# A change to a kernel

A Trainium2 kernel in Tile. Each change is traced through the code before it is run; then its result is given, and at the end why.

## The inputs

From the reference program:

~~~python
D_MODEL = 1024
BATCH = 1
SEQ = 256
DEPTH = 2
CHUNK = 64
Q_BLOCK = 128
N_A_LAYERS = (DEPTH + 1) // 2
N_B_LAYERS = DEPTH - N_A_LAYERS
A_HEADS = 16
A_HEAD_DIM = D_MODEL // A_HEADS
B_HEADS = 16
NOPE_DIM = 64
ROPE_DIM = 32
V_DIM = 64
Q_RANK = 768
KV_RANK = 256
ROPE_THETA = 10000.0
N_EXPERTS = 16
N_GROUPS = 4
EXPERTS_PER_GROUP = N_EXPERTS // N_GROUPS
GROUP_SCORE_TOP = 2
TOP_K = 2
D_EXPERT = 512
EPS = 1e-6
DEPTH_2 = 4
N_MIXERS = 3
N_RET = (DEPTH_2 + 2) // 3
N_MOBA = (DEPTH_2 + 1) // 3
N_DIFF = DEPTH_2 // 3
RET_HEADS = 4
RET_DK = D_MODEL // RET_HEADS
RET_DV = 2 * RET_DK
RET_CHUNK = 128
ROPE_BASE = 10000.0
ATTN_HEADS = 16
HEAD_DIM = D_MODEL // ATTN_HEADS
MOBA_BLOCK = 256
MOBA_TOPK = 3
MOBA_Q_CHUNK = 16
DIFF_HEADS = ATTN_HEADS // 2
DIFF_V_DIM = 2 * HEAD_DIM
ATTN_Q_BLOCK = 128
REL_BUCKETS = 32
REL_MAX_EXACT = REL_BUCKETS // 2
REL_MAX_DISTANCE = 1024
D_FF = 4 * D_MODEL
NEG = -1e30
_drawn_inputs = setup_inputs
def setup_inputs(seed=0):
    out = dict(first_inputs(seed))
    for name, value in second_inputs(seed + 1).items():
        if name != "x":
            out[name + "_2"] = value
    return out
def setup_inputs(seed=0):
    import zlib
    import numpy as np
    out = dict(_drawn_inputs(seed))
    spreads = {}
    factors = {'b_norm_g': 8.0,
     'b_q_norm_g': 8.0,
     'moba_q_norm_2': 8.0,
     'moba_k_norm_2': 8.0,
     'diff_q_norm_2': 8.0,
     'diff_k_norm_2': 8.0,
     'diff_subln_2': 22.395}
    for name, (base, spread) in spreads.items():
        noise = np.random.default_rng([zlib.crc32(name.encode()), seed]).standard_normal(out[name].shape)
        drawn = base * np.exp(spread * noise) if base else spread * noise
        out[name] = __import__('jax').numpy.asarray(drawn.astype(out[name].dtype))
    for name, factor in factors.items():
        out[name] = (out[name] * factor).astype(out[name].dtype)
    return out
~~~

## The kernel

This version passes the check below. Parts that the changes do not touch are left out, as marked.

~~~python
import math
from contextlib import ExitStack, contextmanager, nullcontext
import numpy as np
import concourse.bass as bass
import concourse.tile as tile
from concourse import mybir
from concourse._compat import with_exitstack
F32 = mybir.dt.float32
F32R = mybir.dt.float32r
BF = mybir.dt.bfloat16
I32 = mybir.dt.int32
AF = mybir.ActivationFunctionType
OP = mybir.AluOpType
AX = mybir.AxisListType
PSUM = bass.MemoryType.PSUM
D = 1024
S = 256
NT = S // 128
# ... lines 19 to 21 left out
RAW = 5
BOTH = (True, True)
HM = 3
# ... lines 25 to 40 stand in the diff
    ident = np.eye(128, dtype=f)
    inv = f(10000.0) ** (-np.arange(0, 256, 2, dtype=f) / f(256))
    ang = (np.arange(S, dtype=f)[:, None] * inv[None, :].astype(f)).astype(f)
# ... lines 44 to 72 left out
    return {"ident": ident, "ret": ret, "first": first, "narrow": narrow,
            "sel": sel.reshape(16, 2048)}
class Net:
    def __init__(self, ctx, tc, I, C, out):
        self.ctx, self.tc, self.nc, self.I, self.out = ctx, tc, tc.nc, I, out
        nc = self.nc
# ... lines 79 to 85 stand in the diff
        self.raw = e(tc.tile_pool(name="raw", bufs=RAW))
        self.hl = e(tc.tile_pool(name="hl", bufs=HL))
        self.part = UNIT // 2
        self.hp = e(tc.tile_pool(name="hp", bufs=1))
        self.cm = e(tc.tile_pool(name="cm", bufs=2))
        self.sm = e(tc.tile_pool(name="sm", bufs=3))
        self.c = self.one.tile([128, 8], F32, name="c")
        nc.sync.dma_start(self.c, I["c"].rearrange("b (k p) -> p (b k)", p=128))
        self.ident = self.one.tile([128, 128], F32, name="ident")
        nc.sync.dma_start(self.ident, C["ident"])
        self.C = C
        self.x = self.one.tile([128, NT, D], F32, name="x")
        self.r = self.one.tile([128, NT], F32, name="rx")
        self.diag = self.one.tile([128, NT, 128], F32, name="diag")
        self.jk = e(tc.tile_pool(name="jk", bufs=1))
        self.pending = None
    def bank(self, tag):
        return self.ps.tile([128, 512], F32, name="%s__%s_" % (tag, self.ph), tag=tag, bufs=self.banks[tag])
    def pacc(self):
        return self.bank("acc")
    def ppj(self):
        return self.bank("pj")
    def pat(self):
        return self.bank("at")
    def psc(self):
        return self.bank("sc")
    def load(self, ap, k, n):
        raw = self.raw.tile([128, UNIT], F32, name="raw", tag="raw")
# ... lines 114 to 120 stand in the diff
        r = self.load(ap, k, n).rearrange("p k n -> p (k n)")
        wh, wl = [], []
        step = max(1, self.part // n)
        for k0 in range(0, k, step):
            m = min(step, k - k0)
# ... lines 126 to 137 stand in the diff
        return wh, wl
    def rows(self, w, k0, kn, c0, cn):
        return w[k0 * 128:(k0 + kn) * 128, c0:c0 + cn].rearrange("(k p) n -> p k n", p=128)
    def tok_mm(self, ps, hT, tok, unit, kn, k0, first, last):
# ... lines 142 to 144 left out
        t = slice(tok * 128, tok * 128 + 128)
        for k in range(kn):
            mm(ps, hi[:, k0 + k, t], wh[k], start=first and k == 0, stop=False)
            mm(ps, hi[:, k0 + k, t], wl[k], start=False, stop=False)
            mm(ps, lo[:, k0 + k, t], wh[k], start=False, stop=last and k == kn - 1)
    def feat_mm(self, ps, hT, unit, kn, c0, cn=128):
# ... lines 151 to 153 left out
        c = slice(c0, c0 + cn)
# ... lines 155 to 158 left out
    def acc_mm(self, acc, aT, units, first, last):
# ... lines 160 to 162 left out
        for tok in range(NT):
# ... lines 164 to 174 left out
    def to_T(self, src, dst, k0, tok, n=4, gain=None, diag=None):
        nc = self.nc
        hi, lo = dst
        ps = self.pat()
# ... lines 179 to 185 left out
            t = self.cm.tile([128, 512], F32, name="xg", tag="xg")[:, :n * 128].rearrange("p (k t) -> p k t", k=n)
# ... lines 187 to 200 left out
    def phase(self, name, **banks):
        self.ph = name.replace("_", "")
        self.banks = banks or dict(acc=4, pj=2, at=2)
        with self.tc.tile_pool(name=name, bufs=2, reuse_waits="tile") as p, \
                self.tc.tile_pool(name=name + "_ps", bufs=1, space=PSUM, reuse_waits="tile") as ps:
# ... lines 206 to 210 left out
        self.nc.scalar.dma_start(g, bass.AP(tensor=ap_row.tensor, offset=ap_row.offset, ap=[[0, 128], [1, n]]))
        return g
    def rsqrt(self, v, n):
# ... lines 214 to 221 left out
        cols = [slice(i, i + 1) for i in range(n)] if n <= 2 else []
# ... lines 223 to 230 left out
    def rstd(self, srcs, n):
        nc = self.nc
        c = len(srcs)
        m = max(len(s) for s in srcs)
        ss = self.sm.tile([128, c, m], F32, name="ss", tag="ss%d_%d" % (c, m))
        for i, pieces in enumerate(srcs):
# ... lines 237 to 243 stand in the diff
        else:
            nc.vector.tensor_scalar(v, ss[:, :, 0], EPS, None, op0=OP.add)
        return self.rsqrt(v, c)
    def prenorm(self, gain):
        x = self.x
        hT = self.new_hT()
        diag = self.pending
        if diag is not None:
            g = self.sm.tile([128, 8], F32, name="gfg", tag="gfg")
            self.nc.vector.tensor_tensor(g, gain, self.column("final_norm_g", 0), OP.mult)
            gain = g
        for tok in range(NT):
            for half in range(2):
                self.to_T(x[:, tok, half * 512:half * 512 + 512], hT, half * 4, tok, gain=gain[:, half * 4:half * 4 + 4],
                          diag=None if diag is None else diag[:, tok, :])
        if diag is not None:
            self.final_norm()
        r = self.rstd([[x[:, tok, 0:512], x[:, tok, 512:1024]] for tok in range(NT)], D)
        return hT, r
    def add_x(self, acc, scale=None):
        nc, x = self.nc, self.x
        for tok in range(NT):
            for half in range(2):
                xs = x[:, tok, half * 512:half * 512 + 512]
                if scale is None:
                    i = nc.vector.tensor_tensor(xs, acc[tok][half], xs, OP.add)
# ... lines 270 to 276 stand in the diff
        done = 0
        for g in range(n):
            aTs[g] = mix(g, *cur)
            if g + 1 < n:
                cur = proj(g + 1)
            last = g - lag if g + 1 < n else n - 2
            while done <= last:
# ... lines 284 to 286 left out
    def heads(self, proj, mix, wo, gate=None):
# ... lines 288 to 290 left out
        def add(xs, ps, g):
            if gate is not None:
# ... lines 293 to 299 stand in the diff
            if g < 3:
                cur = proj(g + 1)
            self.spare()
        if gate is not None:
            gate = self.gate(gate)
        for j in range(4):
            u = self.unit(self.rows(wo, 0, 6, j * 256, 256), 6, 256)
# ... lines 307 to 309 left out
            c = slice(j * 256, j * 256 + 256)
            add(x[:, :, c], ps.rearrange("p (t n) -> p t n", t=NT),
                None if gate is None else gate[:, None, c].to_broadcast([128, NT, 256]))
            self.spare()
        if gate is not None:
            warm = self.sm.tile([128, 1], F32, name="warm", tag="warm")
            nc.scalar.activation(warm, aT[0][:, 7, S - 1:S].bitcast(F32), AF.Sigmoid)
        wh, wl = self.unit(self.rows(wo, 6, 2, 0, 1024), 2, 1024)
        for tok in range(NT):
            for half in range(2):
                c = slice(half * 512, half * 512 + 512)
# ... lines 321 to 329 left out
    def _mlp(self, i):
# ... lines 331 to 335 left out
        acc = self.new_acc()
        def up(c):
            aT = self.new_aT()
            for j in range(2):
# ... lines 340 to 347 left out
                nc.scalar.copy(h, rl)
                nc.vector.tensor_tensor(aT[1][:, 2 * j:2 * j + 2, :].rearrange("p k t -> p (k t)"), rl,
                                        h.bitcast(F32), OP.subtract)
            return aT
        def down(c, aT):
            us = [self.unit(self.rows(wd, c * 4 + 2 * j, 2, 0, 1024), 2, 1024) for j in range(2)]
            self.acc_mm(acc, aT, us, c == 0, c == 7)
        def up_tok():
            aT = self.new_aT()
            us = [self.unit(self.rows(wu, 0, 8, j * 256, 256), 8, 256) for j in range(2)]
# ... lines 358 to 365 left out
            return aT
        prev = up_tok()
# ... lines 368 to 373 stand in the diff
        with self.phase("ret%d" % i):
            self._retention(i, j)
    def _retention(self, i, j):
# ... lines 377 to 381 left out
        hT, r = self.prenorm(self.column("norm1_2", i * D))
        w, wo = self.I["ret_w_in_2"][j], self.I["ret_w_out_2"][j]
        acc = self.new_acc()
        def rotary(c0):
            u = self.unit(self.rows(w, 0, 8, c0, 256), 8, 256)
# ... lines 387 to 393 left out
            nc.vector.tensor_tensor(a, pv, cos[:, None, :].to_broadcast([128, 2, S]), OP.mult)
            nc.vector.tensor_tensor(b, pv, sin[:, None, :].to_broadcast([128, 2, S]), OP.mult)
# ... lines 396 to 398 left out
        def proj(h):
            v = self.wk.tile([128, NT, 512], F32, name="rv", tag="rv")
            g = self.wk.tile([128, NT, 512], F32, name="rg", tag="rg")
            for kind, c0 in (("v", 2048 + h * 512), ("g", 4096 + h * 512)):
                us = [self.unit(self.rows(w, 4 * m, 4, c0, 512), 4, 512) for m in range(2)]
                pss = [self.ppj() for _ in range(NT)]
                for tok in range(NT):
# ... lines 406 to 409 left out
                    else:
                        nc.scalar.activation(g[:, tok], pss[tok], AF.Silu, scale=r[:, tok:tok + 1])
# ... lines 412 to 414 left out
        def mix(h, q, k, v, g):
            ps = self.pat()
# ... lines 417 to 426 left out
            for tok in range(NT):
                po = self.pat()
                nc.tensor.matmul(po, sd[:, tok * 128:tok * 128 + 128], v[:, 0], start=True, stop=tok == 0)
                if tok:
                    nc.tensor.matmul(po, sd[:, 256:384], v[:, 1], start=False, stop=True)
# ... lines 432 to 441 stand in the diff
                og = self.wk.tile([128, 512], F32, name="og", tag="og")
                nc.vector.scalar_tensor_tensor(og, po, rr, g[:, tok], op0=OP.mult, op1=OP.mult)
                self.to_T(og, aT, 0, tok)
            return aT
        def out(h, aT):
            us = [self.unit(self.rows(wo, h * 4 + 2 * m, 2, 0, 1024), 2, 1024) for m in range(2)]
            self.acc_mm(acc, aT, us, h == 0, h == 3)
        self.pipeline(proj, mix, out)
        self.add_x(acc)
    def probs(self, q, k, bias, qb, scale=1.0):
# ... lines 452 to 482 left out
    def attend(self, q, k, v, bias, qb, scale=1.0):
# ... lines 484 to 492 left out
        po = self.pat()
        for (h, kb, _), t in zip(blocks, pT):
            nc.tensor.matmul(po[:, h * 64:h * 64 + 64], t, v(kb, h), start=kb == 0, stop=kb == nb - 1)
        nc.vector.tensor_tensor(o.rearrange("p (h d) -> p h d", d=64),
                                po[:, :256].rearrange("p (h d) -> p h d", d=64),
                                rs.rearrange("p m s -> p (m s)")[:, :, None].to_broadcast([128, 4, 64]), OP.mult)
        return o
    def make_bias(self):
        nc = self.nc
        n = self.mods.tile([32, 768], F32, name="narrow", tag="gate", bufs=1)
        nc.scalar.dma_start(n, self.C["narrow"][:, 0:768])
        self.dist = nc.dram_tensor("bias_by_distance", (16, 384), F32, kind="Internal").ap()
        self.bias = nc.dram_tensor("bias_rows", (16, 128, 385), F32, kind="Internal").ap()
        rb = self.wk.tile([32, 16], F32, name="rb", tag="rb")
        nc.scalar.dma_start(rb, self.I["rel_bias_2"])
        ps = self.pat()
        nc.tensor.matmul(ps[:16, :384], rb, n[:, 0:384], start=True, stop=True)
# ... lines 510 to 521 stand in the diff
                                            ap=[[384, 128], [128 * 385, 4], [1, 256]]))
        return t
    def head_gain(self, ap, factor):
# ... lines 525 to 534 left out
    def _attn_layer(self, i, kind):
# ... lines 536 to 555 left out
        def proj(g):
# ... lines 557 to 559 left out
            bias = self.load_bias(g)
            ss = self.sm.tile([128, NT, 8], F32, name="qss", tag="qss")
            pss = []
            for tok in range(NT):
# ... lines 564 to 566 left out
                sq = self.wk.tile([128, 512], F32, name="sq", tag="sq")
# ... lines 568 to 593 left out
        def mix(g, aT, qT, kT, v, bias):
# ... lines 595 to 600 left out
            for qb in range(NT):
                nb = qb + 1
                if diff:
# ... lines 604 to 611 left out
                    po = self.pat()
# ... lines 613 to 616 left out
                    ss = self.sm.tile([128, 2], F32, name="dss", tag="dss")
                    for dh in range(2):
                        junk = self.jk.tile([128, 512], F32, name="junk", tag="junk")
                        nc.scalar.activation(junk[:, :128], po[:, dh * 128:dh * 128 + 128], AF.Square,
                                             accum_out=ss[:, dh:dh + 1])
# ... lines 622 to 631 left out
    def prepare(self):
        nc, I = self.nc, self.I
        nc.scalar.activation(self.c, self.c, AF.Silu)
        rows = self.mods.tile([128, 1024], F32, name="vrows", tag="gate", bufs=1)[:, 0:256].rearrange("p (j q) -> p j q", j=2)
        at = 0
        self.col = {}
        for j, names in enumerate((("b_mod", "kv_b_mod"),
# ... lines 639 to 641 left out
            for name in names:
                v = I[name]
                n = v.shape[0] * (v.shape[1] if len(v.shape) > 1 else 1) // 128
                v = v.rearrange("l (j q) -> (l j) q", q=128) if len(v.shape) > 1 else v.rearrange("(j q) -> j q", q=128)
                nc.sync.dma_start(rows[at:at + n, j, :], v)
                self.col[name] = j, at
                at += n
            self.col[j] = at
        self.cols = self.one.tile([128, 2, 128], F32, name="vcols", tag="vcols")
        ps = self.pat()
        for j in range(2):
            n = self.col[j]
            nc.tensor.transpose(ps[:, j * 128:j * 128 + n], rows[0:n, j, :], self.ident[0:n, 0:n])
            nc.vector.tensor_copy(self.cols[:, j, 0:n], ps[:, j * 128:j * 128 + n])
        f = self.b1.tile([128, 641], F32, name="first", tag="first")
        nc.scalar.dma_start(f, self.C["first"])
        self.tri, self.stri, self.causal, self.chunk = [f[:, k * 128:k * 128 + 128] for k in range(4)]
        self.slot, self.fold, self.slotp = f[:, 512:576], f[:, 576:640], f[:, 640:641]
        self.identb = self.b1.tile([16, 16], BF, name="identb", tag="identb")
# ... lines 661 to 666 stand in the diff
        nc.scalar.dma_start(pi, I["positions"].rearrange("b (t p) -> p (b t)", p=128))
        pf = self.b1.tile([128, NT], F32, name="pf", tag="pf")
        nc.vector.tensor_copy(pf, pi)
        inv = self.b1.tile([128, 16], F32, name="inv", tag="inv")
        nc.scalar.dma_start(inv, bass.AP(tensor=self.C["narrow"].tensor, offset=self.C["narrow"].offset + 768,
                                         ap=[[0, 128], [1, 16]]))
        ang = self.b1.tile([128, NT, 16], F32, name="ang", tag="ang")
        n = self.b1.tile([128, NT, 16], F32, name="angn", tag="angn")
# ... lines 675 to 678 left out
        nc.vector.tensor_scalar(n, n, big, None, op0=OP.subtract)
# ... lines 680 to 684 left out
        s = self.b1.tile([128, NT, 16], F32, name="hs", tag="hs")
        nc.scalar.activation(s, ang, AF.Sin, scale=0.5)
# ... lines 687 to 689 left out
        self.rc = self.b1.tile([128, NT, 2, 16], F32, name="rc", tag="rc")
        self.rsn = self.b1.tile([128, NT, 2, 16], F32, name="rsn", tag="rsn")
# ... lines 692 to 695 left out
    def column(self, name, k0, n=8):
        j, at = self.col[name]
        return self.cols[:, j, at + k0 // 128:at + k0 // 128 + n]
    def mod(self, w, c0, bias, gain=None):
        nc = self.nc
        self.nmod += 1
# ... lines 702 to 731 stand in the diff
        nc = self.nc
        self.finish()
        ps = self.pat()
        nc.tensor.transpose(ps[0:8, 0:128], col, self.ident)
        row = self.cm.tile([128, 512], F32, name="xg", tag="xg")[0:8, 0:128]
        nc.vector.tensor_copy(row, ps[0:8, 0:128])
        g = self.mods.tile([128, D], F32, name="gate", tag="gate", bufs=1)
        for half in range(2):
            ps = self.pat()
            for k in range(4):
                kk = half * 4 + k
                nc.tensor.matmul(ps[:, k * 128:k * 128 + 128], self.ident[0:8, kk:kk + 1].to_broadcast([8, 128]), row,
# ... lines 744 to 749 stand in the diff
        for _ in range(len(self.queue) if n is None else min(n, len(self.queue))):
            self.queue.pop(0)()
        if not self.queue:
            self.finish()
    def split_mod(self, hi, lo, ps, A, SH, k, both=False):
        nc = self.nc
        t = self.mods.tile([128, S], F32, name="hm", tag="hm", bufs=HM)
        if len(hi.shape) == 3:
            t = t.rearrange("p (a b) -> p a b", a=hi.shape[1])
        nc.scalar.activation(hi, ps, AF.Identity, bias=SH[:, k:k + 1], scale=A[:, k:k + 1])
        if both:
            nc.scalar.activation(t, ps, AF.Identity, bias=SH[:, k:k + 1], scale=A[:, k:k + 1])
        else:
            nc.vector.tensor_scalar(t, ps, A[:, k:k + 1], SH[:, k:k + 1], op0=OP.mult, op1=OP.add)
        nc.vector.tensor_tensor(lo, t, hi.bitcast(F32), OP.subtract)
    def norm_x(self):
        nc, x = self.nc, self.x
# ... lines 767 to 773 stand in the diff
        hT = hT or self.new_hT()
        banks = [] if banks is None else banks
        for k0 in range(0, 8, 2):
            if len(banks) <= k0 // 2:
                ps = self.pat()
                banks.append(ps)
                for k in range(2):
                    for tok in range(NT):
                        nc.tensor.matmul(ps[:, k * 256 + tok * 128:k * 256 + tok * 128 + 128],
                                         x[:, tok, (k0 + k) * 128:(k0 + k) * 128 + 128], diag[:, tok, :],
                                         start=True, stop=True)
            ps = banks[k0 // 2]
            for k in range(2):
# ... lines 787 to 800 stand in the diff
    def _forgetting(self, A, SH, G):
        nc, I = self.nc, self.I
# ... lines 803 to 805 left out
        nc.scalar.dma_start(wf, self.rows(w, 0, 8, 3072, 16))
# ... lines 807 to 809 left out
        nc.vector.tensor_tensor(both, self.ident[0:48, 0:16], self.ident[0:48, 32:48], OP.add)
        lf = self.wk.tile([128, NT, 48], F32, name="lf", tag="lf", bufs=1)
        nc.vector.memset(lf, 0.0)
        def forget():
            ws = self.wk.tile([128, 8, 32], F32R, name="ws", tag="ws", bufs=1)
            nc.scalar.copy(ws[:, :, 0:16], wf)
            nc.vector.tensor_tensor(ws[:, :, 16:32], wf, ws[:, :, 0:16].bitcast(F32), OP.subtract)
            ps = self.pat()
# ... lines 818 to 821 left out
            zt = self.cm.tile([128, 512], F32, name="xg", tag="xg")[0:32, 0:S]
# ... lines 823 to 844 left out
        def decay(g):
            b0 = self.wk.tile([128, 4, 128], F32, name="b0", tag="b0")
            b1 = self.wk.tile([128, 4, S], F32, name="b1", tag="b1")
# ... lines 848 to 898 left out
    def latent(self, kvA, kvSH, A, SH, G):
        with self.tc.tile_pool(name="lat", bufs=1, reuse_waits="tile") as keep:
# ... lines 901 to 914 left out
        for tok in range(NT):
# ... lines 916 to 931 left out
        for tok in range(NT):
# ... lines 933 to 939 left out
        ps = self.ppj()
        for tok in range(NT):
# ... lines 942 to 945 left out
        for tok in range(NT):
# ... lines 947 to 949 left out
    def _latent_heads(self, cqT, ckvT, rq, rkv, kr, G):
# ... lines 951 to 955 left out
        def proj(g):
# ... lines 957 to 960 left out
            def finish(src, dst, tok):
                pt = self.pat()
                for h in range(4):
                    nc.tensor.transpose(pt[0:96, h * 128:h * 128 + 128], src[:, h, :], self.ident)
                nc.scalar.copy(dst[:, :, tok * 128:tok * 128 + 128],
                               pt[0:96, :].rearrange("p (h t) -> p h t", h=4))
# ... lines 967 to 996 left out
    CAP = 64
# ... lines 998 to 1001 left out
        for tok in range(NT):
# ... lines 1003 to 1010 left out
        for tok in range(NT):
# ... lines 1012 to 1014 left out
        for tok in range(NT):
# ... lines 1016 to 1027 left out
                    xn = self.cm.tile([128, 512], F32, name="xg", tag="xg")
# ... lines 1029 to 1063 left out
    def router(self, layer, A, SH):
# ... lines 1065 to 1069 left out
        nc.scalar.dma_start(rb, bass.AP(tensor=v.tensor, offset=v.offset, ap=[[0, 128], [1, 16]]))
        rwA = self.b1.tile([128, 8, 16], F32, name="rwA", tag="rwA")
        nc.vector.tensor_tensor(rwA, rw, A[:, :, None].to_broadcast([128, 8, 16]), OP.mult)
        rsh = self.b1.tile([128, 16], F32, name="rsh", tag="rsh")
        ps = self.pat()
        for k in range(8):
            nc.tensor.matmul(ps[:, 0:16], SH[:, k:k + 1].to_broadcast([128, 128]), rw[:, k, :], start=k == 0, stop=k == 7)
        nc.vector.tensor_copy(rsh, ps[:, 0:16])
        AS = self.b1.tile([128, 2, 8], F32, name="AS", tag="AS%d" % layer)
        ps, pc = self.pat(), self.pat()
        row = self.cm.tile([128, 512], F32, name="xg", tag="xg")[0:8, 0:256]
        for j, v in enumerate((A, SH)):
            nc.tensor.transpose(ps[0:8, j * 128:j * 128 + 128], v, self.ident)
        nc.vector.tensor_copy(row, ps[0:8, 0:256])
        for j in range(2):
            for q in range(4):
                for k in range(4):
                    nc.tensor.matmul(pc[32 * q:32 * q + 32, j * 8 + k * 2:j * 8 + k * 2 + 2],
                                     row[:, j * 128:j * 128 + 128].rearrange("c (p k) -> c k p", k=4)[:, k, :],
                                     self.ident[0:8, 0:8].rearrange("c (m q) -> c q m", m=2)[:, q, :], start=True, stop=True)
        nc.vector.tensor_copy(AS.rearrange("p j (m k) -> p j k m", m=2), pc[:, 0:16].rearrange("p (j k m) -> p j k m", j=2, m=2))
        return rwA, rb, rsh, AS
    def moe(self, layer, G, router):
# ... lines 1093 to 1104 stand in the diff
        r = self.rstd([[x[:, tok, 0:512], x[:, tok, 512:1024]] for tok in range(NT)], D)
        outer = self.wk
        pre = ExitStack()
        self.wk = pre.enter_context(self.tc.tile_pool(name="moe_route", bufs=2, reuse_waits="tile"))
        wg, wu, wd = I["exp_w_gate"][layer], I["exp_w_up"][layer], I["exp_w_down"][layer]
        top, comb_ = self.route(outer, r, hh, hl, *router)
        gA, gSH = router[3][:, 0], router[3][:, 1]
        top = top.rearrange("p (t g) i -> p t (g i)", t=NT)
        ps = self.pat()
        nc.tensor.matmul(ps[:, 0:16], self.stri, top[:, 0, :], start=True, stop=True)
        nc.tensor.matmul(ps[:, 16:32], self.stri, top[:, 1, :], start=True, stop=False)
        nc.tensor.matmul(ps[:, 16:32], self.ones, top[:, 0, :], start=False, stop=True)
        for tok in range(NT):
            nc.tensor.matmul(ps[0:1, 32:48], self.ones[:, 0:1], top[:, tok, :], start=tok == 0, stop=tok == 1)
        comb = outer.tile([128, NT, 16], F32, name="combk", tag="combk", bufs=1)
        nc.vector.tensor_copy(comb, comb_)
        most = self.sm.tile([1, 1], I32, name="most", tag="most", bufs=2)
        nc.vector.tensor_reduce(most, ps[0:1, 32:48], AX.X, OP.max)
# ... lines 1123 to 1125 left out
        over = self.sm.tile([128, NT, 16], F32, name="over", tag="over", bufs=1)
        nc.vector.scalar_tensor_tensor(over, pos, float(CAP) + 0.5, comb, op0=OP.is_gt, op1=OP.mult)
        ps = self.pat()
        for tok in range(NT):
# ... lines 1130 to 1133 left out
        self.wk = outer
        mm = nc.tensor.matmul
        def gather(g, bank=self.pat):
            oh = self.wk.tile([128, NT, 4, CAP], F32R, name="oh", tag="oh", bufs=1)
            xg = self.wk.tile([128, 8, 4, CAP], F32, name="xgt", tag="xgt")
            back = self.wk.tile([128, 4, S], F32R, name="back", tag="back")
            cs = self.wk.tile([128, 4], F32, name="cs", tag="cs")
# ... lines 1141 to 1195 left out
        def up(e, res):
            xg = sent[e // 4][0]
# ... lines 1198 to 1207 left out
            nc.scalar.copy(t.rearrange("c (j k p) -> c j k p", j=2, k=2), ps.rearrange("c (j p k) -> c j k p", j=2, k=2))
            res.append(t)
            yield
        def act(gu):
            ps = self.pat()
            pv = ps.rearrange("p (f j c) -> p f j c", j=2, f=4)
            for f in range(4):
                nc.tensor.transpose(ps[:, f * 128:f * 128 + 128], gu[:, f * 128:f * 128 + 128], self.ident)
# ... lines 1216 to 1219 left out
        def down(e, sg):
            ps = self.pat()
            ws = fetch(near(wd[e], 0, 2), 2, 1024) + fetch(near(wd[e], 2, 2), 2, 1024)
            for f in range(4):
                for half in range(2):
                    mm(ps[half * CAP:half * CAP + CAP, :], sg[:, f, :], ws[f][:, half * 512:half * 512 + 512],
# ... lines 1226 to 1233 stand in the diff
            for tok in range(NT):
                for j in range(2):
                    for half in range(2):
                        c = slice(half * CAP, half * CAP + CAP)
                        mm(acc[tok][half], back[c, e % 4, tok * 128:tok * 128 + 128], dv[j][c, :],
# ... lines 1239 to 1241 left out
        last = next(steps)
        with self.tc.issue_after(last.ins):
            for _ in steps:
                pass
            cur = []
# ... lines 1247 to 1252 stand in the diff
                steps = gather(e // 4 + 1)
            nxt = []
            ups = up(e + 1, nxt) if e + 1 < 16 else iter(())
            next(ups, None)
            sg = act(cur[0])
            next(steps, None)
            next(ups, None)
            if dv is not None:
# ... lines 1261 to 1274 stand in the diff
              self.wk.tile([128, 8, S], F32R, name="oTl", tag="oTl", bufs=1))
        for k in range(8):
            ps = self.pat()
            for tok in range(NT):
                for j, src in enumerate((hh, hl)):
                    nc.tensor.matmul(ps[:, tok * 128:tok * 128 + 128], src[:, tok, k * 128:k * 128 + 128].bitcast(F32),
                                     self.ident, start=j == 0, stop=j == 1)
            self.split_mod(hT[0][:, k, :], hT[1][:, k, :], ps[:, 0:256], A, SH, k)
        cols = nc.dram_tensor("over_%d" % layer, (16, 128, NT), F32, kind="Internal").ap()
        for tok in range(NT):
            nc.sync.dma_start(cols[:, :, tok].rearrange("e p -> p e"), over[:, tok, :])
        keep = self.raw, self.hl, self.part
        one = ExitStack()
        self.raw = self.hl = one.enter_context(self.tc.tile_pool(name="over_w%d" % layer, bufs=1))
        self.part = UNIT
        wg, wu, wd = I["exp_w_gate"][layer], I["exp_w_up"][layer], I["exp_w_down"][layer]
        with self.tc.For_i(0, 16, 1) as e:
            col = self.wk.tile([128, NT], F32, name="col", tag="col", bufs=1)
            nc.sync.dma_start(col, cols[bass.ds(e, 1)].rearrange("o p t -> p (o t)"))
            def rows(w, k0, kn, c0, cn):
                v = w[bass.ds(e, 1), k0 * 128:(k0 + kn) * 128, c0:c0 + cn]
                return v.rearrange("o (k p) n -> p (o k) n", p=128)
# ... lines 1297 to 1313 left out
            acc = self.new_acc()
# ... lines 1315 to 1324 left out
        self.raw, self.hl, self.part = keep
    def final_norm(self):
        nc, x = self.nc, self.x
        v = self.I["final_norm_g"]
        gf = self.wk.tile([128, NT, 512], F32, name="gf", tag="rv").rearrange("p a b -> p (a b)")
        nc.sync.dma_start(gf, bass.AP(tensor=v.tensor, offset=v.offset, ap=[[0, 128], [1, D]]))
        for tok in range(NT):
            nc.vector.scalar_tensor_tensor(x[:, tok], x[:, tok], self.r[:, tok:tok + 1], gf, op0=OP.mult, op1=OP.mult)
        self.pending = None
    def first_block(self):
        I = self.I
        with self.tc.tile_pool(name="b1", bufs=1) as b1, \
                self.tc.tile_pool(name="mods", bufs=2) as mods:
            self.b1, self.mods = b1, mods
            self.queue, self.plan = [], []
            self.finish = lambda: None
            self.nmod = 0
            self.plan = list(PLAN0)
            def layer(i, j, gain=None):
                return self.mod(I["w_mod"][i], j * D, self.column("b_mod", (6 * i + j) * D), gain)
            with self.phase("start"):
                self.prepare()
                self.norm_x()
# ... lines 1348 to 1354 stand in the diff
            def rope():
                with self.tc.issue_after(self.mark):
                    self.rope()
            def router(i):
                self.finish()
                spot.append(self.router(i, A1, SH1))
            G = layer(0, 2)
            SH1 = layer(0, 3)
            A1 = layer(0, 4, gain=ffn[0])
            self.queue.append(lambda: router(0))
            spot = []
            self.queue.append(rope)
            G1 = layer(0, 5)
            kSH = self.mod(I["kv_w_mod"], 0, self.column("kv_b_mod", 0))
            kA = self.mod(I["kv_w_mod"], D, self.column("kv_b_mod", D), self.column("kv_norm_g", 0))
            SH2 = layer(1, 0)
            A2 = layer(1, 1, gain=self.column("b_norm_g", 0))
            self.forgetting(A, SH, G)
            self.moe(0, G1, spot[0])
            SH, A = SH2, A2
            self.left = len(self.queue)
            G = layer(1, 2)
# ... lines 1377 to 1404 left out
def kernel(**inputs):
# ... lines 1406 to 1409 left out
    def take(name, a):
        a = np.ascontiguousarray(a)
        arrays[f"in_{name}_dram"] = a
        return nc.dram_tensor(f"in_{name}_dram", a.shape, mybir.dt.from_np(a.dtype), kind="ExternalInput").ap()
# ... lines 1414 to 1420 left out
~~~

## The check

Each version is built for the chip and then run in the instruction-level simulator with its race detector on. The run must end, and the outputs must be finite and agree with the reference within bounds. A version can fail by a data race, a semaphore race, a deadlock, NaN or inf, wrong values, a read of memory that it has not written, or a refusal by the build. The simulator fills memory that was never written with NaN and refuses most reads of bytes that still belong to an earlier tile. Tile gives a tile its slot at its first write; tiles of one tag take their slots in the order in which the code first writes them, while other ready work may be reordered; a deadlock over slots is found when the kernel is built.

## Change 1, to the kernel above

~~~diff
--- before.py
+++ after.py
@@ -25,16 +25,15 @@
 LX = 1
 RA = 3
 GU = 2
-GE = 4
-HOLD = dict(ret0=2, mlp0=2, mlp1=2, mlp2=2, mlp3=2, moba=4)
-SPL = {'fgt': (1, 0)}
+HOLD = dict(ret0=0, latpre=0, mlp0=2, mlp1=2, mlp2=2, mlp3=2, moba=4)
+SPL = {}
 HL = 6
 WX = 2
 HOMES = "rhrhxhrhrhxhr"
 MF = {5: 1, 13: 1, 14: 1, 15: 1}
 BOTHL = (True, False)
 PLAN0 = [2, 1, 1, 1, 3, 1, 3, 1, 2, 0, 2, 1, 2, 1, 0, 0, 1, 3, 1, 0]
-PLAN1 = [1, 1, 1, 3, 0, 0, 2, 0, 1, 1, 1, 1, 0, 2, 0, 2]
+PLAN1 = [1, 1, 1, 3, 0, 0, 2, 0, 1, 1, 1, 1, 0, 2, 0, 3]
 def shape_constants():
     f = np.float32
     p = np.arange(128)
@@ -79,7 +78,7 @@
         e = ctx.enter_context
         self.ph = "pre"
         self.nu = self.nsplit = 0
-        self.last = None
+        self.last = ()
         self.queue, self.plan = [], []
         self.finish = lambda: None
         self.one = e(tc.tile_pool(name="one", bufs=1))
@@ -114,7 +113,7 @@
         rv = raw[:, :k * n].rearrange("p (k n) -> p k n", k=k)
         aps = [ap] if len(ap.shape) == 3 else [ap[:, m] for m in range(ap.shape[1])]
         for m, a in enumerate(aps):
-            self.nc.sync.dma_start(rv[:, m * a.shape[1]:(m + 1) * a.shape[1]], a)
+            self.loaded = self.nc.sync.dma_start(rv[:, m * a.shape[1]:(m + 1) * a.shape[1]], a).ins
         return rv
     def unit(self, ap, k, n):
         nc = self.nc
@@ -126,12 +125,15 @@
             h = self.hl.tile([128, self.part], F32R, name="wh", tag="wh")
             l = self.hl.tile([128, self.part], F32R, name="wl", tag="wl")
             p = r[:, k0 * n:(k0 + m) * n]
-            nc.scalar.copy(h[:, :m * n], p)
             self.nu += 1
             sh = SPL.get(self.ph, ())
             eng = nc.gpsimd if sh and self.nu % sh[0] in sh[1:] else nc.vector
             self.nsplit += 1
-            with self.tc.issue_after(self.last) if self.last and self.nsplit > HOLD.get(self.ph, 99) else nullcontext():
+            hold = self.last if self.nsplit > HOLD.get(self.ph, 99) else ()
+            with ExitStack() as e:
+                for i in hold:
+                    e.enter_context(self.tc.issue_after(i))
+                nc.scalar.copy(h[:, :m * n], p)
                 eng.tensor_tensor(l[:, :m * n], p, h[:, :m * n].bitcast(F32), OP.subtract)
             wh += [h[:, i * n:i * n + n] for i in range(m)]
             wl += [l[:, i * n:i * n + n] for i in range(m)]
@@ -237,7 +239,7 @@
             for j, p in enumerate(pieces):
                 junk = self.jk.tile([128, 512], F32, name="junk", tag="junk")
                 w = p.shape[-1]
-                nc.scalar.activation(junk[:, :w], p, AF.Square, scale=n ** -0.5, accum_out=ss[:, i, j:j + 1])
+                self.sq = nc.scalar.activation(junk[:, :w], p, AF.Square, scale=n ** -0.5, accum_out=ss[:, i, j:j + 1]).ins
         v = self.sm.tile([128, c], F32, name="var", tag="var%d" % c)
         if m == 2:
             nc.vector.scalar_tensor_tensor(v, ss[:, :, 0], EPS, ss[:, :, 1], op0=OP.add, op1=OP.add)
@@ -270,7 +272,7 @@
                 else:
                     i = nc.vector.scalar_tensor_tensor(xs, acc[tok][half], scale[:, tok:tok + 1], xs,
                                                        op0=OP.mult, op1=OP.add)
-        self.last = i.ins
+        self.last = (i.ins,)
     def pipeline(self, proj, mix, out, n=4, lag=2):
         cur = proj(0)
         aTs = {}
@@ -293,7 +295,7 @@
                 t = self.cm.tile([128, 512], F32, name="xg", tag="xg").rearrange("p (t n) -> p t n", t=xs.shape[1])
                 nc.vector.tensor_tensor(t, ps, g, OP.mult)
                 ps = t
-            self.last = nc.vector.tensor_tensor(xs, ps, xs, OP.add).ins
+            self.last = (nc.vector.tensor_tensor(xs, ps, xs, OP.add).ins,)
         cur = proj(0)
         for g in range(4):
             mix(g, aT, *cur)
@@ -368,6 +370,9 @@
         for c in range(8):
             nxt = up(c + 1) if c + 1 < 8 else None
             down(c, prev)
+            if i == 0:
+                with self.tc.issue_after(self.loaded):
+                    self.spread_bias(c)
             prev = nxt
         self.add_x(acc, r2)
     def retention(self, i, j):
@@ -432,10 +437,7 @@
                 rt = r[:, tok:tok + 1]
                 ss = self.sm.tile([128, 1], F32, name="oss", tag="oss")
                 junk = self.jk.tile([128, 512], F32, name="junk", tag="junk")
-                mid = nc.scalar.activation(junk, po, AF.Square, scale=rt, accum_out=ss)
-                if i == 0 and h == 1 and tok == 0:
-                    with self.tc.issue_after(mid.ins):
-                        self.spread_bias()
+                nc.scalar.activation(junk, po, AF.Square, scale=rt, accum_out=ss)
                 nc.vector.tensor_scalar(ss, ss, 1.0 / 512, EPS, op0=OP.mult, op1=OP.add)
                 rr = self.rsqrt(ss, 1)
                 nc.vector.tensor_tensor(rr, rr, rt, OP.mult)
@@ -510,12 +512,10 @@
         r = self.wk.tile([16, 384], F32, name="bd", tag="bd")
         nc.vector.tensor_tensor(r, ps[:16, :384], n[:16, 384:768], OP.add)
         nc.scalar.dma_start(self.dist, r)
-    def spread_bias(self):
+    def spread_bias(self, g):
         d = self.dist
-        for g in range(4):
-            self.nc.scalar.dma_start(self.bias[4 * g:4 * g + 4, :, 0:384],
-                                     bass.AP(tensor=d.tensor, offset=d.offset + g * 4 * 384,
-                                             ap=[[384, 4], [0, 128], [1, 384]]))
+        self.nc.sync.dma_start(self.bias[2 * g:2 * g + 2, :, 0:384],
+                               bass.AP(tensor=d.tensor, offset=d.offset + g * 2 * 384, ap=[[384, 2], [0, 128], [1, 384]]))
     def load_bias(self, g):
         t = self.wk.tile([128, 4, 256], F32, name="bias", tag="bias", bufs=3)
         self.nc.scalar.dma_start(t, bass.AP(tensor=self.bias.tensor, offset=self.bias.offset + g * 4 * 128 * 385 + 127,
@@ -661,6 +661,10 @@
         nc.vector.tensor_copy(self.identb, self.ident[0:16, 0:16])
         self.ones = self.b1.tile([128, 128], F32, name="ones", tag="ones")
         nc.vector.memset(self.ones, 1.0)
+        self.pick = self.b1.tile([128, 2], F32, name="pick", tag="pick")
+        nc.vector.memset(self.pick, 0.0)
+        for j in range(4):
+            nc.vector.memset(self.pick[32 * j:32 * j + 1, j % 2:j % 2 + 1], 1.0)
     def rope(self):
         nc, I = self.nc, self.I
         pi = self.b1.tile([128, NT], I32, name="pi", tag="pi")
@@ -702,30 +706,47 @@
         col = self.b1.tile([128, 8], F32, name="mod", tag="mod%d" % self.nmod)
         spot = {}
         def step(u):
-            half = u // 2
-            r = self.load(self.rows(w, u % 2 * 4, 4, c0 + half * 512, 512), 4, 512)
-            if u % 2 == 0:
-                spot["acc"] = self.mods.tile([128, 512], F32, name="macc", tag="macc")
+            side = self.ph == "start"
+            r = self.load(self.rows(w, 2 * u, 2, c0, 1024), 2, 1024)
+            if u == 0:
+                spot["acc"] = self.mods.tile([128, 1024], F32, name="macc", tag="macc")
             acc = spot["acc"]
-            for k in range(4):
-                kk = u % 2 * 4 + k
-                if kk == 0:
-                    i = nc.vector.tensor_scalar(acc, r[:, k, :], self.c[:, 0:1], None, op0=OP.mult)
+            if side:
+                ps = self.pat()
+                for k in range(2):
+                    for half in range(2):
+                        j = 32 * (2 * k + half)
+                        nc.tensor.matmul(ps[j:j + 32, :], self.c[:, 2 * u + k:2 * u + k + 1].to_broadcast([128, 32]),
+                                         r[:, k, half * 512:half * 512 + 512], start=True, stop=True)
+                if u == 0:
+                    i = nc.vector.tensor_copy(acc[:, 0:512], ps)
                 else:
-                    i = nc.vector.scalar_tensor_tensor(acc, r[:, k, :], self.c[:, kk:kk + 1], acc, op0=OP.mult,
-                                                       op1=OP.add)
+                    i = nc.vector.tensor_tensor(acc[:, 0:512], ps, acc[:, 0:512], OP.add)
+            else:
+                for k in range(2):
+                    kk = 2 * u + k
+                    if kk == 0:
+                        i = nc.vector.tensor_scalar(acc, r[:, k, :], self.c[:, 0:1], None, op0=OP.mult)
+                    else:
+                        i = nc.vector.scalar_tensor_tensor(acc, r[:, k, :], self.c[:, kk:kk + 1], acc, op0=OP.mult,
+                                                           op1=OP.add)
             with self.tc.issue_after(i.ins):
                 self.finish()
-            if u % 2:
-                self.finish = lambda: total(acc, slice(4 * half, 4 * half + 4))
-        def total(acc, c):
+            if u == 3:
+                self.finish = lambda: total(acc, side)
+        def total(acc, side):
             self.finish = lambda: None
             ps = self.pat()
-            for f in range(4):
-                nc.tensor.matmul(ps[:, f:f + 1], acc[:, f * 128:f * 128 + 128], self.ones[:, 0:1], start=True, stop=True)
-            self.mark = nc.vector.tensor_tensor(col[:, c], ps[:, 0:4], bias[:, c], OP.add).ins
+            for f in range(8):
+                if side:
+                    nc.tensor.matmul(ps[:, f:f + 1], acc[:, f % 4 * 128:f % 4 * 128 + 128],
+                                     self.pick[:, f // 4:f // 4 + 1], start=True, stop=True)
+                else:
+                    nc.tensor.matmul(ps[:, f:f + 1], acc[:, f * 128:f * 128 + 128], self.ones[:, 0:1], start=True,
+                                     stop=True)
+            self.mark = nc.vector.tensor_tensor(col, ps[:, 0:8], bias, OP.add).ins
             if gain is not None:
-                nc.vector.scalar_tensor_tensor(col[:, c], col[:, c], 1.0, gain[:, c], op0=OP.add, op1=OP.mult)
+                nc.vector.scalar_tensor_tensor(col, col, 1.0, gain, op0=OP.add, op1=OP.mult)
         self.queue += [lambda u=u: step(u) for u in range(4)]
         return col
     def gate(self, col):
@@ -744,6 +765,22 @@
                                  start=True, stop=True)
             nc.scalar.copy(g[:, half * 512:half * 512 + 512], ps)
         return g
+    def gate_halves(self, col):
+        nc = self.nc
+        self.finish()
+        ps = self.pat()
+        nc.tensor.transpose(ps[0:8, 0:128], col, self.ident)
+        row = self.cm.tile([128, 512], F32, name="xg", tag="xg")[0:8, 0:128]
+        nc.vector.tensor_copy(row, ps[0:8, 0:128])
+        g = self.mods.tile([128, D], F32, name="gate", tag="gate", bufs=1)[:, 0:512]
+        ps = self.pat()
+        for half in range(2):
+            for k in range(4):
+                kk = half * 4 + k
+                nc.tensor.matmul(ps[half * 64:half * 64 + 64, k * 128:k * 128 + 128],
+                                 self.ident[0:8, kk:kk + 1].to_broadcast([8, 64]), row, start=True, stop=True)
+        nc.scalar.copy(g, ps)
+        return g
     def spare(self):
         self.fill(self.plan.pop(0) if self.plan else 0)
     def fill(self, n=None):
@@ -767,7 +804,8 @@
         r = self.rstd([[x[:, tok, 0:512], x[:, tok, 512:1024]] for tok in range(NT)], D)
         nc.vector.tensor_copy(self.r, r)
         for tok in range(NT):
-            nc.vector.tensor_scalar(self.diag[:, tok, :], self.ident, r[:, tok:tok + 1], None, op0=OP.mult)
+            i = nc.vector.tensor_scalar(self.diag[:, tok, :], self.ident, r[:, tok:tok + 1], None, op0=OP.mult)
+        self.last = (i.ins, self.sq)
     def modnorm(self, A, SH, both=(True, True), banks=None, hT=None):
         nc, x, diag = self.nc, self.x, self.diag
         self.finish()
@@ -787,14 +825,6 @@
                 self.split_mod(hT[0][:, k0 + k, :], hT[1][:, k0 + k, :], ps[:, k * 256:k * 256 + 256], A, SH, k0 + k,
                                both[k])
         return hT
-    def add_gated(self, acc, G):
-        nc, x = self.nc, self.x
-        for tok in range(NT):
-            for half in range(2):
-                c = slice(half * 512, half * 512 + 512)
-                t = self.cm.tile([128, 512], F32, name="xg", tag="xg")
-                nc.vector.tensor_tensor(t, acc[tok][half], G[:, c], OP.mult)
-                self.last = nc.vector.tensor_tensor(x[:, tok, c], x[:, tok, c], t, OP.add).ins
     def forgetting(self, A, SH, G):
         with self.phase("fgt", sc=4, pj=2, at=2):
             self._forgetting(A, SH, G)
@@ -1093,12 +1123,14 @@
         nc = self.nc
         hh, hl = [t.rearrange("p k t -> p (k t)").rearrange("p (t d) -> p t d", t=NT) for t in self.new_hT()]
         with self.phase("moe%d" % layer):
-            over, most, G = self._moe(layer, G, router, hh, hl)
+            over, most = self._moe(layer, G, router, hh, hl)
             n = nc.values_load(most, min_val=0, max_val=S)
+            last = self.last
         with self.tc.If(n > self.CAP, preferred_fallthrough_block=False):
             with self.phase("over%d" % layer):
-                self._overflow(layer, router[3][:, 0], router[3][:, 1], G, hh, hl, over)
+                self._overflow(layer, router[3][:, 0], router[3][:, 1], self.gate(G), hh, hl, over)
                 self.norm_x()
+        self.last = last
     def _moe(self, layer, G, router, hh, hl):
         nc, I, x = self.nc, self.I, self.x
         CAP = self.CAP
@@ -1226,8 +1258,10 @@
                        start=f == 0, stop=f == 3)
             dv = [self.wk.tile([128, 512], F32R, name="dv", tag="dv%d" % j) for j in range(2)]
             cs = sent[e // 4][2][:, e % 4:e % 4 + 1]
-            nc.scalar.mul(dv[0], ps, cs)
-            nc.vector.scalar_tensor_tensor(dv[1], ps, cs, dv[0].bitcast(F32), op0=OP.mult, op1=OP.subtract)
+            t = self.wk.tile([128, 512], F32, name="dg", tag="dg", bufs=1)
+            nc.vector.scalar_tensor_tensor(t, ps, cs, gates, op0=OP.mult, op1=OP.mult)
+            nc.scalar.copy(dv[0], t)
+            nc.vector.tensor_tensor(dv[1], t, dv[0].bitcast(F32), OP.subtract)
             return dv
         def put_back(e, dv):
             back = sent[e // 4][1]
@@ -1247,6 +1281,7 @@
             for _ in up(0, cur):
                 pass
         acc = self.new_acc()
+        gates = self.gate_halves(G)
         dv = None
         for e in range(16):
             if e % 4 == 0 and e < 12:
@@ -1261,14 +1296,12 @@
                 put_back(e - 1, dv)
             next(steps, None)
             dv = down(e, sg)
-            if e == GE:
-                G = self.gate(G)
             self.fill(MF.get(e, 0))
             cur = nxt
         put_back(15, dv)
-        self.add_gated(acc, G)
+        self.add_x(acc)
         self.norm_x()
-        return over, most, G
+        return over, most
     def _overflow(self, layer, A, SH, G, hh, hl, over):
         nc, I, x = self.nc, self.I, self.x
         hT = (self.wk.tile([128, 8, S], F32R, name="oTh", tag="oTh", bufs=1),
@@ -1348,7 +1381,6 @@
                 ffn = [self.column("ffn_norm_g", i * D) for i in range(2)]
                 SH = layer(0, 0)
                 A = layer(0, 1, self.column("a_norm_g", 0))
-                self.queue = [self.queue[i] for i in (0, 1, 4, 5, 2, 3, 6, 7)]
                 self.fill()
                 self.make_bias()
                 self.finish()
~~~

### Trace

**Step 1, the hunks in order.**
- Constants: `GE` goes, `ret0` and `latpre` hold from the first split, `SPL` is empty, and the last entry of `PLAN1` is 3.
- `self.last` becomes a tuple. `load` records `self.loaded`.
- `unit` puts the ScalarE copy and the subtract behind the held instructions. `rstd` records `self.sq`.
- `add_x` and `heads` store one-element tuples.
- `spread_bias(g)` moves from `ret0` to `mlp0`: eight SP-queue DMAs of two heads each.
- New `self.pick` [128, 2] in `b1`.
- `mod`: rows of 2x1024, `macc` [128, 1024], a TensorE path in phase "start", one `total` per column set.
- New `gate_halves`: tag "gate", [128, 512] used.
- `norm_x` sets `self.last`. `add_gated` goes.
- `moe` calls `self.gate(G)` inside the `If` and restores `self.last`.
- `down` multiplies by `gates` through the new tag "dg". The loop's gate call goes.
- The permutation of the queue in "start" goes.

**Step 2, holds.** Can an edge point forward? `self.last` always names an instruction already traced. For `(i.ins, self.sq)` the first is VectorE and the second ScalarE, so the subtract gets one edge and the copy the other. Both lead backwards and no cycle arises. After the `If`, `self.last = last` brings back the pair traced before it, so no later edge points into the conditional block.

**Step 3, bias rows.** `c` runs 0..7. `g=0` writes heads 0-1, `g=3` heads 6-7, `g=7` heads 14-15, so all 16 are written. The source offset `g * 2 * 384` matches. `load_bias` reads address 127+384p+j = 385p+(127-p+j), columns 0 to 382, all inside `0:384`. `_mlp` with i=0 is traced before the moba layer, the first that needs a bias. `self.loaded` is an SP DMA, and so is the spread.

**Step 4, the TensorE path of `mod`.** With `j = 32 * (2 * k + half)`, the outputs start at partitions 0, 32, 64, 96: four column tiles of one bank, each with `start=True`. The Trainium skill, on the PSUM page, makes the cleared region the bank on the quadrants written, so no output disturbs another. For u=0, k=1, half=1 column `self.c[:, 1:2]` meets `r[:, 1, 512:1024]` at 96; for u=3 the columns are 6 and 7. `tensor_copy` reads 128x512 fully written words.

`self.pick` has ones at rows 0 and 64 in column 0, and at rows 32 and 96 in column 1. That is the sum over k for each half. `total` reads `acc[:, f % 4 * 128 ...]`, columns 0-511 only, so the unwritten upper half of `macc` is never read. `prepare` writes `pick` before `self.fill()`. Since `self.ph` is "start" for all eight steps drained there, no column set mixes the two paths.

**Step 5, the other path.** Eight products over `acc` [128, 1024], each `ps[:, f:f+1]` with start and stop, then a [128, 8] add. SH and A now run one after the other, so one pending `finish` suffices: the next set's u=0 calls it.

**Step 6, gated experts.** In `gate_halves`, kk=5 (half 1, k=1) writes `ps[64:128, 128:256]` with row 5, that is G[640:768]. `down` puts output columns 512-1023 on partitions 64-127, so the layouts agree. `scalar_tensor_tensor(t, ps, cs, gates)` has one PSUM tensor input, which is legal. `dv[0]` and `dv[1]` both read `t` before the single "dg" slot turns over. `add_x(acc)` adds the already gated sum. `gates` is assigned before the first `down`.

Space grows by about 4 KiB in `macc` and 2 KiB in "dg"; the total cannot be formed from the printed lines.

**Step 7, `self.gate(self)` inside the `If`.** Its argument in `moe` is the column `G`, and its first act is `self.finish()`. Can a column set be pending there? If so, `total` is traced inside the conditional, and it resets `self.finish = lambda: None`, so the path that skips the block never writes that column.

Queue after "start":
- G 0-3, SH1 4-7, A1 8-11
- router 12, rope 13
- G1 14-17, kSH 18-21, kA 22-25
- SH2 26-29, A2 30-33

`PLAN0` sums to 26. If all of it is spent before `moe`, steps 0-25 are done and kA is pending. `gate_halves` settles kA outside any conditional.

Then `self.fill(MF.get(e, 0))` takes one step at e=5, 13, 14 and 15: steps 26, 27, 28, 29. The last is SH2 with u=3, which sets `self.finish = lambda: total(acc, side)`. The queue still holds A2, so `fill` does not call `finish`. `put_back(15, dv)`, `add_x` and `norm_x` show no call of it in their printed lines.

The next call met is the one in `self.gate(G)`, under `tc.If(n > self.CAP)`.

**Step 8, are the 26 steps really spent?** The number of `spare` calls in the forgetting phase is partly in lines left out. A cross-check: `self.left = len(self.queue)` after `moe` would be 4, A2 alone. Layer 1's G, SH, A, router and G1 come to 4+4+4+1+4 = 17, and the new `PLAN1` sums to 17. The plans look fully spent, which supports 26. A spent count of 18 or 22 would also leave a finished set pending at e=15; 20, 21 or 25 would not.

**Step 9, what follows.** The earlier code called `self.gate(G)` at e=4 in straight-line code, so a set pending at e=15 went on to a later straight-line call. Now SH2's `nc.vector.tensor_tensor(col, ps[:, 0:8], bias, OP.add)` stands in the block only.

With 256 tokens, two of sixteen experts each, the mean load is 32 against `CAP = 64`. The block is then probably skipped, though the load itself is not printed.

SH2's column is its own tag `mod%d` in `b1`, a pool opened at the start of `first_block`; no earlier tile of that tag has written it. `SH, A = SH2, A2` goes to `latent`, where the shift enters the activations. Tile sees a writer in the trace, so nothing obliges the build to object. On the skipped path the bytes are still the simulator's NaN.

For layer 1, once the queue is empty each `fill` ends in `self.finish()`, so nothing stays pending there.

**Step 10, weighing.** The arithmetic of the new paths, the bias move and the holds close. The fault that stands is the pending `total` for SH2 pulled into the overflow block. It depends on the hidden spare count, on the hidden body of `phase` not calling `finish`, and on the block being skipped; the plan sums favour the first and the load the last. The forecast is a failure in which the shift of layer 1 is never written on the path taken, seen first as NaN in the latent phase.

Verdict before the run: it produces NaN or inf (chance of passing: 36 in 100).

### Result

The version read memory that it had not written, or went out of bounds.

~~~text
RuntimeError: Attempt to read data for sbuf tensor mod_262 (id: 47) accessed memory that's uninitialized
~~~

## Trying a fix

Steps 7 and 9 found it: `mod_262`, id 47, is an SBUF tile named `mod`, likely SH2's column, whose pending `total` was traced under `tc.If`. A repair must settle it unconditionally. The end of `_moe` serves, since `self.pat()` still has its pool there.

~~~diff
--- before.py
+++ after.py
@@ -1302,4 +1302,5 @@
         self.add_x(acc)
         self.norm_x()
+        self.finish()
         return over, most
     def _overflow(self, layer, A, SH, G, hh, hl, over):
~~~

The column is now written on both paths, and the `self.finish()` inside `self.gate(G)` meets only the empty function. The added call takes one `at` bank inside the open moe phase and allocates no SBUF tile, so no space total grows. In layer 1 it likely does nothing. What remains is a later fault hidden by the early stop, in the latent phase, the bias rows or the second moe. A pass is more likely than not. Chance of passing: 80 in 100.

The patched version passed the check.

The run confirms that settling the pending column before the `If` closes the fault; the patched version was not run on a chip. The patch cures it and keeps all of the change. It gives up only the freedom to put that column's sum beside later work. Directly after `put_back(15, dv)` would serve as well. That the column is SH2's, and that layer 1 has nothing pending, rests on left-out lines.

## Why change 1 failed

The rule comes from the code and the message: a write traced inside a conditional block is missing when the block is skipped. A call that flushes pending work there takes with it work that the other path needs too, and by resetting `self.finish` it leaves nothing for a later caller.

The earlier kernel called `G = self.gate(G)` at `e == GE`, outside the `If`, and passed the finished G in.

A chip would be harmed (not run): by the code, the skipped path never computes the column and uses whatever the bytes hold.

The trace in hindsight. The cause was reached, but the predicted symptom was not: step 10 says "seen first as NaN in the latent phase", while the message is a refused read of uninitialized memory.

Step 7 decided it, following the pending `total` into the `If`. Its heading "`self.gate(self)`" is false: the code has `self.gate(G)`.

Recounted: `PLAN0` 26, `PLAN1` 17, steps 26 to 29 at e=5, 13, 14 and 15, and bias columns 0 to 382 all hold.

Steps 7 and 8 rested on a left-out count of `spare` calls and on the hidden body of `phase`; step 9 guessed that the block is skipped. The message and the pass of the patched version settle that a pending column was swallowed and the block skipped. That the column is SH2's stays likely.

To carry over. When a call that flushes deferred work moves into a runtime conditional, work out what is pending there and whether its results are read when the block is skipped.
